# A change to a kernel

A Trainium2 kernel in raw Bass. Each change is traced through the code before it is run; then its result is given, and at the end why.

## The inputs

From the reference program:

~~~python
D_MODEL = 1024
BATCH = 1
SEQ = 256
DEPTH = 2
N_MIXERS = 2
N_A = (DEPTH + 1) // 2
N_B = DEPTH // 2
SSM_EXPAND = 2
D_INNER = SSM_EXPAND * D_MODEL
SSM_HEAD_DIM = 64
SSM_HEADS = D_INNER // SSM_HEAD_DIM
SSM_GROUPS = 8
SSM_HPG = SSM_HEADS // SSM_GROUPS
SSM_STATE = 128
CONV_K = 4
CONV_DIM = D_INNER + 2 * SSM_GROUPS * SSM_STATE
SSM_IN_DIM = D_INNER + CONV_DIM + SSM_HEADS
NORM_GROUP = D_INNER // SSM_GROUPS
CHUNK = 128
DT_MIN = 0.001
DT_MAX = 0.1
MLA_HEADS = 16
Q_LORA = 384
KV_LORA = 256
QK_NOPE = 64
QK_ROPE = 32
V_DIM = 64
QK_DIM = QK_NOPE + QK_ROPE
MLA_IN_DIM = Q_LORA + KV_LORA + QK_ROPE
ROPE_THETA = 10000.0
Q_BLOCK = 128
D_FF = 2816
EPS = 1e-6
N_A_LAYERS = DEPTH // 2
N_B_LAYERS = DEPTH - N_A_LAYERS
CONV_WIDTH = 3
N_HEADS = 8
HEAD_DIM = 64
ATT_WIDTH = N_HEADS * HEAD_DIM
RMS_EPS = 1e-6
_drawn_inputs = setup_inputs
def setup_inputs(seed=0):
    out = dict(first_inputs(seed))
    for name, value in second_inputs(seed + 1).items():
        if name != "x":
            out[name + "_2"] = value
    return out
def setup_inputs(seed=0):
    import zlib
    import numpy as np
    out = dict(_drawn_inputs(seed))
    spreads = {}
    factors = {'mla_q_a_norm': 7.234,
     'mla_kv_a_norm': 4.603,
     'mla_q_norm': 7.662,
     'mla_k_norm': 7.533,
     'norm_a_2': 3.686,
     'norm_kv_2': 8.0,
     'norm_b_2': 8.0,
     'norm_f_2': 2.858}
    for name, (base, spread) in spreads.items():
        noise = np.random.default_rng([zlib.crc32(name.encode()), seed]).standard_normal(out[name].shape)
        drawn = base * np.exp(spread * noise) if base else spread * noise
        out[name] = __import__('jax').numpy.asarray(drawn.astype(out[name].dtype))
    for name, factor in factors.items():
        out[name] = (out[name] * factor).astype(out[name].dtype)
    return out
~~~

## The kernel

This version passes the check below. Parts that the changes do not touch are left out, as marked.

~~~python
from contextlib import ExitStack
import numpy as np
import concourse.bass as bass
from concourse import mybir
P = 128
T = 256
TB = T // P
D = 1024
KD = D // P
FF = 2816
KF = FF // P
CW = 256
# ... lines 13 to 22 left out
QK = NOPE + ROPE
# ... lines 24 to 44 left out
PAIRED = (2, 4, 6, 8)
# ... lines 46 to 54 left out
def down_unit_at(order, n):
    at = order.index(n)
    return at + sum(m in PAIRED for m in order[:at])
# ... lines 58 to 71 left out
def weight_norm(u):
    def first(name):
        return sum(len(UNITS_OF[before.rstrip("0123")]) for before in PHASES[:PHASES.index(name)])
    n = u - first("stick")
    if 0 <= n < 8:
        return [(512 * k, 512 * k + 512, (NORM_KV, NORM_B)[n // 4] + 4 * (n % 2) + k) for k in range(4)]
    n = u - first("mamba") - 25
# ... lines 79 to 83 left out
MAMBA_TURNS = {"dt": 1, "acs": 1, "btok": 1, "xs": 1, "cb": 1, "y": 1, "decay": 0, "state": 0, "g": TB}
# ... lines 85 to 116 left out
def mamba_slots(n):
    found = []
    if n == 0:
        found.append(("dt", 0))
    if n == 8:
        found.append(("acs", 0))
    if n in (4, 6):
        found.append(("btok", (n - 4) // 2))
    if n in (12, 14, 16, 18):
        found.append(("xs", (n - 12) // 2))
    if n >= 21:
        found.append(("g", n - 21))
    if 12 <= n < 14 + G:
        found.append(("cb", n - 12))
    for name, first in (("y", 13), ("decay", 12), ("state", 13)):
        if 0 <= n - first < G:
            found.append((name, n - first))
    return found
# ... lines 135 to 147 left out
def program(nc, t, out):
# ... lines 149 to 153 left out
    with ctx:
        def sem(name):
            return ctx.enter_context(nc.semaphore(name))
        def sb(name, shape, dt=F32):
            return ctx.enter_context(nc.sbuf_tensor(name, shape, dt))
        def overlaid(*specs):
            with ExitStack() as inner:
                return [inner.enter_context(nc.sbuf_tensor(*s)) for s in specs]
# ... lines 162 to 166 left out
        xT_hi, xT_lo = overlaid(("xT_hi", [P, KD, T], F32R), ("xT_lo", [P, KD, T], F32R))
        _, t1, _, t2 = overlaid(("_x1", [P, 5 * T], F32), ("t1", [P, 512], F32), ("_x2", [P, 6 * T], F32),
# ... lines 169 to 183 left out
        newton, rot = overlaid(("newton", [P, 2, MH], F32), ("rot", [P, 4, HALF], F32))
# ... lines 185 to 197 left out
        hT_hi, hT_lo = overlaid(("hT_hi", [P, KF, T], F32R), ("hT_lo", [P, KF, T], F32R))
        BT, CT, Btok, conv, E, xdt, xdtd, state, dtT = overlaid(
# ... lines 200 to 202 left out
        k_tok, qT, kT = overlaid(("k_tok", [P, TB, MH, QK], F32), ("qT", [P, MH, T], F32),
                                 ("kT", [P, MH, T], F32))
        (o_tok,) = overlaid(("o_tok", [P, TB, MH * VD], F32))
        (squares,) = overlaid(("squares", [P, TB, MH, QK], F32))
        zr1, _, zn0, zr0, _, zn1 = overlaid(
# ... lines 208 to 212 left out
        sg, h, junk, xn = overlaid(("sg", [P, TB, CW], F32), ("h", [P, TB, CW], F32),
                                   ("junk", [P, D], F32), ("xn", [P, TB, D], F32))
        (sz, _, ys, xsT, off, dtv, dta, dte, dt, ea, dA, nacs, eacs, dend, gss, gms, grs, sz0) = overlaid(
# ... lines 216 to 221 left out
        (kv_tok, q_tok, proj, lss, lms, lrs, kr, rope_a, rope_b, qss, qrs, kss, krs, nbias, pinv, kcol) = overlaid(
# ... lines 223 to 228 left out
        (_, pm, _, pT) = overlaid(
            ("_kv", [P, TB, MH, NOPE + VD + 1], F32), ("pm", [P, 3, 512], F32),
            ("_q1", [P, MH, QK], F32), ("pT", [P, 2, 512], F32))
        (c_sb, g_sb, v_sb, y_sb, _, ct, ft) = overlaid(
            ("c_sb", [P, T], F32), ("g_sb", [P, T], F32), ("v_sb", [P, T], F32), ("y_sb", [P, T], F32),
            ("_xn2", [P, D + TB * D], F32), ("ct", [P, TB, 512], F32), ("ft", [P, 4, T], F32))
        (s_kT, _, s_v, s_qT, s_g, og) = overlaid(
            ("s_kT", [P, 4, T], F32), ("_xn", [P, D + TB * D], F32), ("s_v", [P, TB, AW], F32),
            ("s_qT", [P, 4, T], F32), ("s_g", [P, 4, T], F32), ("og", [P, 2, T], F32))
        (f_gain,) = overlaid(("f_gain", [P, D], F32))
# ... lines 239 to 245 stand in the diff
            ("causal", [P, P], F32), ("strict", [P, P], F32))
        sb("region_g", [P, 9024])
        def psum(name, n):
            return ctx.enter_context(nc.psum_tensor(name, [P, n, 512], F32))
        acc = psum("acc", 4)
        tr = psum("tr", 2)
        aux = psum("aux", 2)
# ... lines 253 to 255 left out
        raw_landed = [sem(f"raw_landed{i}") for i in range(RING)]
        hi_ready = sem("hi_ready")
        lo_ready = sem("lo_ready")
        unit_used = sem("unit_used")
        half_done = sem("half_done")
        t_made = sem("t_made")
# ... lines 262 to 267 stand in the diff
        acc_read = [sem(f"acc_read{i}") for i in range(4)]
        turned = sem("turned")
        turn_hi = sem("turn_hi")
        tr_read = [sem(f"tr_read{i}") for i in range(2)]
        x_landed = [[sem(f"x_landed{b}{half}") for half in range(2)] for b in range(TB)]
        norms_landed = sem("norms_landed")
# ... lines 274 to 286 left out
        dve_chain = sem("dve_chain")
# ... lines 288 to 354 left out
        def acc_free(inst, p, b, n=1):
            inst.then_inc(acc_read[2 * (p % 2) + b], n)
        def turn_done(eng, k, more=0):
            eng.wait_ge(tr_read[k % 2], k // 2 + 1 + more)
        def turn_free(inst, k):
            inst.then_inc(tr_read[k % 2], 1)
        def col(n):
            return cols[:, n // P, n % P:n % P + 1]
        def z_banks(pl, odd):
            return (acc[:, 2 * (pl % 2):2 * (pl % 2) + 2, :] if odd else tr), aux[:, odd, :]
# ... lines 365 to 401 left out
        def _(sp):
# ... lines 403 to 406 left out
            def load(u, pieces, lap=None):
                if lap is not None:
# ... lines 409 to 508 left out
        def _(pe):
# ... lines 510 to 516 left out
            def claim_turn(k, more=0):
                if k >= 2:
                    turn_done(pe, k - 2, more)
# ... lines 520 to 525 left out
            def input_turn(name, tb, half):
                src = x if unscaled(name) else xn
                if src is xn:
# ... lines 529 to 540 left out
            def first_step(unit_part):
                k = c.turn - 2
                for half in range(2):
                    turn_done(pe, k + half)
# ... lines 545 to 547 left out
                for half in range(2):
                    turn_done(pe, k + 2 + half)
                    unit_part(half, 1)
            def scaled_step(quarter, between=lambda: None):
                k = c.turn - 2
                turn_done(pe, k)
                quarter(0, 0)
                quarter(1, 0)
                turn_done(pe, k + 1)
# ... lines 557 to 561 left out
                turn_done(pe, k + 2)
                quarter(0, 1)
                quarter(1, 1)
                turn_done(pe, k + 3)
                quarter(2, 1)
                quarter(3, 1)
            def token_unit(u, p, k0, nk, kt, width, lap=0, tbs=(0, 1), source=(xT_hi, xT_lo), at=0, done=True, mark=None,
                           stride=None, first=0):
                if first:
                    pe.wait_ge(first_lo, first)
# ... lines 572 to 659 left out
            def ffn(f):
# ... lines 661 to 665 left out
                if u0 == 0:
                    k = c.turn - 2
                    def piece(u, part, tb):
                        token_unit(u, p0, 4 * u + 2 * part, 2, KD, 512, tbs=(tb,), done=part == 1 and tb == 1,
                                   at=FIRST * part, first=0 if part else u + 1)
                    turn_done(pe, k)
                    piece(0, 0, 0)
                    turn_done(pe, k + 1)
# ... lines 674 to 678 left out
                    turn_done(pe, k + 2)
                    piece(1, 0, 0)
                    turn_done(pe, k + 3)
# ... lines 682 to 706 left out
                def seven(n, u, p):
                    first, last = n == PAIRED[0], n == PAIRED[-1]
# ... lines 709 to 719 left out
                    turn_done(pe, k0 + n)
                    pe.wait_ge(s_lo_ready, f * (NC // 2) + n // 2 + 1)
                    if first and f == 0:
                        pe.wait_ge(cols_ready, len(row_tiles))
                    elif first:
                        pe.wait_ge(parts_read, f)
                    product(aux[:, 0, :], *rows(0, 0), *block(u, 0), first, last)
# ... lines 727 to 729 left out
                    product(aux[:, 1, :], *row_sum(2), *block(u + 1, 2), first, last)
                    if first:
                        claim_turn(kq)
                    inst = product(tr[:, kq % 2, :], *row_sum(1), *block(u + 1, 0), first, last)
                    if last:
                        inst.then_inc(turned, 1)
                    if first:
                        claim_turn(kp)
                    inst = product(tr[:, kp % 2, :], *row_sum(0), *block(u + 1, 1), first, last)
# ... lines 739 to 741 left out
                sum_units((hT_hi, hT_lo), KF, lambda n: turn_done(pe, k0 + n),
                          middle=lambda: h_turn(k0 + NC - 1), order=down_order(c.next), paired=seven)
            def mamba():
                pe.wait_ge(consts, 9)
                pe.wait_ge(masks_ready, 1)
                def gate_part(quarter, tb):
                    half, second = quarter // 2, quarter % 2
                    token_unit(c.unit + half, c.pair, 2 * quarter, 2, KD, 512, tbs=(tb,), at=FIRST * second,
                               done=tb == 1 and second == 1)
# ... lines 751 to 770 left out
                def small(n, only=None):
                    for name, g in mamba_slots(n):
# ... lines 773 to 800 left out
                        elif name == "xs":
# ... lines 802 to 806 left out
                            for j in range(4):
                                last = pe.transpose(aux[:, 1, j * P:(j + 1) * P], xsT[:, j, P:T], ident[:])
# ... lines 809 to 823 left out
                        elif name == "y":
                            claim_turn(k)
                            pe.wait_ge(xdt_ready, g + 1)
                            turn_done(pe, cb_turn[g])
# ... lines 828 to 834 left out
                        elif name == "state":
# ... lines 836 to 838 left out
                            pe.matmul(aux[:, 0, 0:GW], Btok[:, g, :], xdtd[:], start=True, stop=True)\
# ... lines 840 to 863 left out
                def gated_ready(n):
                    if n in (1, 2, 4):
                        small(22 + (1, 2, 4).index(n))
                    for tb in range(TB):
                        turn_done(pe, g_turn[n // 2] + tb)
                sum_units((hT_hi, hT_lo), DI // P, gated_ready)
            def mla():
# ... lines 871 to 873 left out
                def block(u, s, tb, k0, nk, first, last, width, source, at=0, stride=None):
                    pe.wait_ge(lo_ready, u + 1)
                    p, b = mla_bank(s)
                    if first:
# ... lines 878 to 880 left out
                    for kk in range(nk):
                        w = slice(kk * stride + at, kk * stride + at + width)
                        inst = product(bank(p0 + p, b)[:, 0:width], source[0][:, k0 + kk, ts], source[1][:, k0 + kk, ts],
                                       w_hi[:, u % RING, w], w_lo[:, u % RING, w],
                                       first and kk == 0, last and kk == nk - 1)
                    return inst
                both = (xT_hi, xT_lo)
                def proj_turn(tb, j):
                    acc_done(pe, p0 + mla_bank(2 * tb + j)[0], j)
                    first, n = ((0, 3), (3, 2))[j]
                    turn([(m * P, proj[:, tb, (first + m) * P:(first + m + 1) * P]) for m in range(n)],
# ... lines 892 to 900 left out
                turn_done(pe, k_in)
# ... lines 902 to 905 left out
                turn_done(pe, k_in + 1)
# ... lines 907 to 910 left out
                turn_done(pe, k_in + 2)
# ... lines 912 to 917 left out
                turn_done(pe, k_in + 3)
# ... lines 919 to 924 left out
                for tb in range(TB):
                    for j in range(2):
                        turn_done(pe, k0 + MLA_TURNS["p", tb, j])
# ... lines 928 to 941 left out
                def scores(r):
# ... lines 943 to 946 left out
                    turn_done(pe, k0 + MLA_TURNS["q", tb, h0 // 4])
                    for kb in range(tb + 1):
                        turn_done(pe, k0 + MLA_TURNS["k", kb, h0 // 4])
# ... lines 950 to 960 left out
                def values(r):
                    tb, h0, nh = mla_round(r)
                    turn_done(pe, k0 + MLA_TURNS["t", r])
                    if r >= 2:
                        pe.wait_ge(o_read, r - 1)
                    for j in range(nh):
                        for kb in range(tb + 1):
                            at = (j * (tb + 1) + kb) * P
                            last = pe.matmul(aux[:, r % 2, j * (VD + 1):(j + 1) * (VD + 1)], pT[:, r % 2, at:at + P],
# ... lines 970 to 976 left out
                def out_part(n, tb, kk):
                    u, p = u0 + 8 + n, p0 + SUM_PAIR[tb]
                    pe.wait_ge(lo_ready, u + 1)
                    turn_done(pe, k0 + MLA_TURNS["o", 4 * tb + n])
# ... lines 981 to 1191 left out
            def turn_rows(n, count):
                pe.transpose(aux[:, n == 0, n % 4 * P:n % 4 * P + count], rows[0:count, n, :],
                             ident[0:count, 0:count]).then_inc(cols_turned, 1)
            def keep_busy(n):
                for _ in range(n):
                    pe.matmul(aux[:, 0, 0:P], ident[:], ident[:], start=True, stop=True)
# ... lines 1198 to 1211 left out
        def _(act):
# ... lines 1213 to 1218 left out
            def split(u, lap=None):
# ... lines 1220 to 1223 left out
                elif lap is None:
# ... lines 1225 to 1231 left out
                if norm is None:
                    inst = act.activation(w_hi[:, u % RING, 0:n], raw[:, u % RING, 0:n], ACT.Copy)
                else:
                    for a, b, n in norm:
                        inst = act.activation(w_hi[:, u % RING, a:b], raw[:, u % RING, a:b], ACT.Copy, scale=col(n))
# ... lines 1237 to 1241 left out
            def high(dst, at, k, scale, last):
                inst = act.activation(dst, tr[:, k % 2, at:at + P], ACT.Copy, scale=scale)
                if last:
                    inst.then_inc(turn_hi, 1)
            def split_first(u, part):
# ... lines 1247 to 1251 left out
                for half in range(n):
                    at = slice(part * FIRST + half * FIRST // n, part * FIRST + (half + 1) * FIRST // n)
                    act.activation(w_hi[:, u, at], raw[:, u, at], ACT.Copy).then_inc(hi_ready if part else first_hi, 1)
# ... lines 1255 to 1268 left out
            def input_high(tb):
                for half in range(2):
                    act.wait_ge(turned, c.turn + 1)
                    if not unscaled(c.name):
                        act.activation(xT_hi[:, 4 * half:4 * half + 4, tb * P:(tb + 1) * P],
                                       heads(tr[:, c.turn % 2, :], 4), ACT.Copy).then_inc(turn_hi, 1)
# ... lines 1275 to 1317 left out
            def sums(units, parts=None):
                c.unit += units
                c.pair += 2
                if parts:
                    split_to(c.unit)
                    parts()
                split_to(c.unit + (1 if c.next in SCALED else 2))
            def ffn(f):
# ... lines 1326 to 1330 left out
                def gate(n, lap=0):
                    act.wait_ge(unit_used, lap * 4 + (u0 + 2 * n + 2))
                    for tb in range(TB):
                        act.activation(sg[:, tb, :], bank(p0 + n, tb)[:, 0:CW], ACT.Silu,
                                       scale=rstd[:, tb:tb + 1]).then_inc(gated, 1)
                def hidden_high(n, at, lap=0):
                    k = k0 + n
                    act.wait_ge(turned, lap * 2 + (k + 1))
                    act.activation(hT_hi[:, bass.ds(at, 2), :].rearrange("p f t -> p (f t)"), tr[:, k % 2, :],
                                   ACT.Copy).then_inc(turn_hi, 1)
                def row_copy(i):
                    act.wait_ge(turned, i * 2 + (k0 + 1))
                    act.activation(s_sum[:, bass.ds(i, 1), 2 * P:].rearrange("p a (b t) -> p (a b) t", b=2),
                                   heads(tr[:, k0 % 2, :], 4)[:, 1:4:2, :], ACT.Copy)
                def row_sums_high(i):
                    act.wait_ge(s_made, i + (f * (NC // 2) + 1))
                    act.activation(s_hi[:, bass.ds(i, 1), :].rearrange("p f t -> p (f t)"),
                                   s_sum[:, bass.ds(i, 1), :].rearrange("p f t -> p (f t)"), ACT.Copy)\
# ... lines 1349 to 1355 stand in the diff
                        for v in range(2):
                            split(u0 + 4 + 2 * j + v, 4 * i)
                        if j == 0:
                            row_copy(i)
                        hidden_high(j, i * 4 + 2 * j, i)
                        if j == 0:
# ... lines 1362 to 1372 left out
            def mamba():
# ... lines 1374 to 1378 left out
                for tb in range(TB):
# ... lines 1380 to 1383 left out
                    acc_free(act.activation(dtT[0:NH, tb * P:(tb + 1) * P], bank(c.pair + 1, tb)[0:NH, 0:P],
                                            ACT.Copy), c.pair + 1, tb)
# ... lines 1386 to 1389 left out
                def time_steps():
# ... lines 1391 to 1393 left out
                    link(act.activation(dte[:], dta[:], ACT.Exp, scale=-1.0))
# ... lines 1395 to 1400 left out
                def small(n):
                    slots = []
                    for name, g in mamba_slots(n):
                        slots.append((name, g, c.turn))
                        c.turn += MAMBA_TURNS[name]
                    for name, g, k in sorted(slots, key=lambda slot: slot[0] != "decay"):
                        if name == "acs":
                            act.wait_ge(turned, k + 1)
                            act.activation(eacs[:], tr[:, k % 2, NH:2 * NH], ACT.Exp)
                            act.activation(dend[:], tr[:, k % 2, (TB + 1) * P:(TB + 1) * P + NH], ACT.Exp, scale=-1.0)
                            sums = tr[:, k % 2, 0:TB * NH].rearrange("p (b n) -> p b n", b=TB)
                            act.activation(nacs[:], sums, ACT.Copy, scale=-1.0)
                            turn_free(act.activation(dtT[0:NH, :], tr[0:NH, k % 2, P:P + T], ACT.Copy), k)
                            turn_done(act, k)
                            act.dma_start(decay_rows[:, :], dtT[0:NH, :]).then_inc(sums_stored, 16)
                        elif name == "btok":
                            act.wait_ge(turned, k + 1)
                            turn_free(act.activation(Btok[:, 4 * g:4 * g + 4, :].rearrange("p g n -> p (g n)"),
                                                     tr[:, k % 2, :], ACT.Copy), k)
                        elif name == "xs":
                            act.wait_ge(turned, k + 1)
                            turn_free(act.activation(ys[:, 0, 512 * g:512 * (g + 1)], tr[:, k % 2, :], ACT.Copy), k)
                            act.wait_ge(xs_made, g + 1)
                            act.activation(ys[:, 1, 512 * g:512 * (g + 1)], aux[:, 1, :], ACT.Copy).then_inc(xs_read, 1)
# ... lines 1425 to 1435 left out
                        elif name == "state":
                            act.wait_ge(state_made, g + 1)
                            act.activation(state[:], aux[:, 0, 0:GW], ACT.Copy).then_inc(state_read, 1)
# ... lines 1439 to 1441 left out
                        elif name == "g":
                            for tb in range(TB):
                                act.wait_ge(turned, k + tb + 1)
                                act.activation(hT_hi[:, 4 * g:4 * g + 4, tb * P:(tb + 1) * P],
                                               heads(tr[:, (k + tb) % 2, :], 4), ACT.Copy).then_inc(turn_hi, 1)
                def first_tap(s):
                    act.wait_ge(unit_used, u0 + 2 * s + 2)
                    p = p0 + s
                    if s < 8:
                        if s:
                            act.wait_ge(conv_done, s)
                        for ft in range(4):
                            tile = conv_tile(s) + ft
                            act.activation(conv[:, ft, :], bank(p, ft // 2)[:, ft % 2 * T:(ft % 2 + 1) * T],
                                           ACT.Identity, scale=col(P + 3 * 32 + tile),
# ... lines 1457 to 1513 left out
            def mla():
# ... lines 1515 to 1519 left out
                def read_proj(tb, part):
# ... lines 1521 to 1528 left out
                    acc_free(act.activation(proj[:, tb, at:at + width], bank(p0 + p, b)[:, 0:width], ACT.Copy,
                                            scale=rstd[:, tb:tb + 1]), p0 + p, b)
# ... lines 1531 to 1544 left out
                def read_q(tb, n):
# ... lines 1546 to 1551 left out
                    acc_free(act.activation(q_tok[:, tb].rearrange("p h d -> p (h d)")[:, 512 * n:512 * (n + 1)],
                                            bank(p0 + p, b), ACT.Copy, scale=lrs[:, tb, 0:1]), p0 + p, b)
# ... lines 1554 to 1558 left out
                def read_kv(tb, m):
# ... lines 1560 to 1565 left out
                    acc_free(act.activation(kv_tok[:, tb, 4 * m:4 * m + 4, 0:NOPE + VD], heads(bank(p0 + p, b), 4),
                                            ACT.Copy, scale=lrs[:, tb, 1:2]), p0 + p, b)
# ... lines 1568 to 1580 left out
                def read_turn(kind, tb, quad):
# ... lines 1582 to 1584 left out
                    if kind == "q":
                        inst = act.activation(qT[0:QK, 4 * quad:4 * quad + 4, tb * P:(tb + 1) * P], src, ACT.Copy)
                    else:
                        inst = act.activation(kT[0:QK, 4 * quad:4 * quad + 4, tb * P:(tb + 1) * P], src, ACT.Copy,
                                              scale=kcol[0:QK, :])
                    turn_free(inst, k)
# ... lines 1591 to 1601 left out
                def read_weights(r):
# ... lines 1603 to 1606 left out
                    turn_free(act.activation(pT[:, r % 2, :], tr[:, k % 2, :], ACT.Copy), k)
                def out_high(n):
# ... lines 1609 to 1611 left out
                    act.activation(xT_hi[:, 2 * m:2 * m + 2, tb * P:(tb + 1) * P], heads(tr[:, k % 2, 0:2 * P], 2),
                                   ACT.Copy).then_inc(turn_hi, 1)
# ... lines 1614 to 1691 left out
            def short_conv():
                layer_input()
                for tb in range(TB):
# ... lines 1695 to 1698 left out
                    acc_free(act.activation(ct[:, tb, :], bank(c.pair, tb), ACT.Copy), c.pair, tb)
                    split_to(c.unit + 4)
                for f in range(KD + 1):
                    if f == 1:
                        k = c.turn
                        act.wait_ge(turned, k + 1)
                        turn_free(act.activation(ft[:, :, 0:P], heads(tr[:, k % 2, :], 4), ACT.Copy), k)
                        turn_done(act, k)
                        turn_done(act, k + 1)
                        c.turn += 2
                        act.activation(g_sb[:], ft[:, 3, :], ACT.Silu).then_inc(gate_ready, 1)
                    elif f:
# ... lines 1711 to 1713 left out
                        act.activation(c_sb[:], bank(p, 0)[:, T:2 * T], ACT.Copy)
                        act.activation(g_sb[:], bank(p, 1)[:, T:2 * T], ACT.Silu).then_inc(gate_ready, 1)
                    split_to(c.unit + 2 * f + 4)
                    if f:
                        act.wait_ge(y_ready, f)
                        act.activation(hT_hi[:, f - 1, :], y_sb[:], ACT.Copy).then_inc(yT_hi_ready, 1)
# ... lines 1720 to 1722 left out
            def stick():
                layer_input()
                for n in range(3):
# ... lines 1726 to 1731 left out
                    acc_free(act.activation(dst, bank(p, 0), ACT.Copy, scale=0.125 if n == 2 else 1.0), p, 0)
# ... lines 1733 to 1741 left out
                for two in range(4):
# ... lines 1743 to 1749 left out
                    if two % 2:
                        act.wait_ge(z_size, 2 * two + 2)
                        exped = act.activation(zn[two // 2][:], zn[two // 2][:], ACT.Exp, scale=-1.0)
# ... lines 1753 to 1774 left out
                def out_high(j):
                    act.wait_ge(og_ready, j + 1)
                    act.activation(xT_hi[:, j, :], og[:, j % 2, :], ACT.Copy).then_inc(oT_hi_ready, 1)
# ... lines 1778 to 1785 left out
            def rotation():
# ... lines 1787 to 1790 left out
                act.activation(causal_b[:], causal[:], ACT.Copy)
                act.activation(strict_b[:], strict[:], ACT.Copy).then_inc(masks_ready, 1)
# ... lines 1793 to 1796 left out
            act.activation(ident_b[:], ident[:], ACT.Copy)
# ... lines 1798 to 1802 left out
        def _(dve):
            c = Place()
            linked = [0]
            def note(inst):
                linked[0] += 1
                inst.then_inc(dve_chain, 1)
                return linked[0]
            def link(inst):
                dve.wait_ge(dve_chain, note(inst))
            def split(u, lap=0):
# ... lines 1813 to 1817 left out
                if u + 1 in made:
                    for at in (slice(0, 512), slice(2 * 512, 4 * 512)):
                        inst = dve.tensor_tensor(w_lo[:, u % RING, at], raw[:, u % RING, at],
                                                 w_hi[:, u % RING, at].bitcast(F32), ALU.subtract)
                elif norm is None:
                    inst = dve.tensor_tensor(w_lo[:, u % RING, 0:n], raw[:, u % RING, 0:n],
                                             w_hi[:, u % RING, 0:n].bitcast(F32), ALU.subtract)
                else:
                    for a, b, n in norm:
                        inst = dve.scalar_tensor_tensor(w_lo[:, u % RING, a:b], raw[:, u % RING, a:b], col(n),
                                                        w_hi[:, u % RING, a:b].bitcast(F32), ALU.mult, ALU.subtract)
# ... lines 1829 to 1841 left out
            def split_half(u, half):
                at = slice(half * UNIT // 2, (half + 1) * UNIT // 2)
                dve.wait_ge(hi_ready, u + 1)
                inst = dve.tensor_tensor(w_lo[:, u % RING, at], raw[:, u % RING, at], w_hi[:, u % RING, at].bitcast(F32),
                                         ALU.subtract)
# ... lines 1847 to 1849 left out
            def low(dst, hi, at, k, scale, last):
                inst = dve.scalar_tensor_tensor(dst, tr[:, k % 2, at:at + P], scale, hi.bitcast(F32),
                                                ALU.mult, ALU.subtract)
                if last:
                    turn_free(inst, k)
            def input_low(name, tb, halves=(0, 1)):
                for half in halves:
                    c.high += 1
                    dve.wait_ge(turn_hi, c.high)
                    if not unscaled(name):
                        at = (slice(None), slice(4 * half, 4 * half + 4), slice(tb * P, (tb + 1) * P))
                        turn_free(dve.tensor_tensor(xT_lo[at], heads(tr[:, c.turn % 2, :], 4), xT_hi[at].bitcast(F32),
                                                    ALU.subtract), c.turn)
# ... lines 1863 to 1900 left out
            def last_sums(scale):
                for n, (tb, nh) in enumerate(((0, 0), (0, 1), (1, 0), (1, 1))):
# ... lines 1903 to 1906 left out
                    xs = x[:, tb, 512 * nh:512 * (nh + 1)]
                    acc_free(dve.scalar_tensor_tensor(xs, bank(c.pair + tb, nh), scale, xs, ALU.mult, ALU.add),
                             c.pair + tb, nh)
                    if n >= 2:
                        result(n - 2)
            def sums(units, scale, parts=None):
                c.unit += units
                c.sums += 1
# ... lines 1915 to 1928 stand in the diff
                if c.next == "end":
                    last_sums(scale)
                else:
                    dve.wait_ge(half_done, c.sums)
                    add(0, 0)
# ... lines 1934 to 1952 left out
            def ffn(f):
# ... lines 1954 to 1964 left out
                def hidden_low(n, at, lap=0):
                    k = k0 + n
                    dve.wait_ge(turn_hi, lap * 2 + (h0 + n + 1))
                    turn_free(dve.tensor_tensor(
                        hT_lo[:, bass.ds(at, 2), :].rearrange("p f t -> p (f t)"), tr[:, k % 2, :],
                        hT_hi[:, bass.ds(at, 2), :].rearrange("p f t -> p (f t)").bitcast(F32), ALU.subtract), k)
                def row_sums(i):
# ... lines 1972 to 1975 left out
                    dve.tensor_tensor(s[0], blocks[:, 0:2, :], s[4], ALU.subtract).then_inc(s_chain, 1)
                    dve.wait_ge(s_chain, i * 2 + (f * (NC // 2) * 2 + 1))
                    dve.tensor_tensor(s[2], s[1], blocks[:, 0:1, :], ALU.subtract).then_inc(s_chain, 1)
                    dve.wait_ge(s_chain, i * 2 + (f * (NC // 2) * 2 + 2))
                    dve.tensor_tensor(s[3], blocks[:, 2:3, :], s[2], ALU.add).then_inc(s_made, 1)
                def row_sums_low(i):
                    dve.wait_ge(s_hi_ready, i + (f * (NC // 2) + 1))
                    low, full, high = (v[:, bass.ds(i, 1), :].rearrange("p f t -> p (f t)") for v in (s_lo, s_sum, s_hi))
                    dve.tensor_tensor(low, full, high.bitcast(F32), ALU.subtract).then_inc(s_lo_ready, 1)
# ... lines 1985 to 2010 stand in the diff
                        for v in range(2):
                            split(u0 + 4 + 2 * j + v, 4 * i)
                        if j == 0:
                            row_sums(i)
                        hidden_low(j, i * 4 + 2 * j, i)
# ... lines 2016 to 2029 left out
                sums(DOWN, 0.5, add_parts)
            def mamba():
# ... lines 2032 to 2036 left out
                def time_steps(k):
# ... lines 2038 to 2041 left out
                    turn_free(inst, k)
                    turn_done(dve, k)
# ... lines 2044 to 2050 left out
                def small(n, conv_step=None):
                    for name, g in mamba_slots(n):
                        k = c.turn
                        c.turn += MAMBA_TURNS[name]
                        if name == "dt":
                            dt_turn.append(k)
                        elif name == "cb":
                            cb_turn[0] = k
                            dve.wait_ge(turned, k + 1)
                            if g >= 2:
                                if g == 2:
                                    turn_done(dve, acs_turn[0])
# ... lines 2063 to 2065 left out
                            if g >= G:
                                turn_free(inst, k)
                                turn_done(dve, k)
                            elif g >= 2:
                                dve.wait_ge(dve_chain, note(inst))
# ... lines 2071 to 2076 left out
                            if conv_step is not None:
                                taps(conv_step, 0)
                        elif name == "decay":
# ... lines 2080 to 2085 left out
                            turn_free(inst, k)
                        elif name == "y":
                            dve.wait_ge(turned, k + 1)
                            v = ys[:, :, g * GW:(g + 1) * GW]
                            turn_free(dve.tensor_tensor(v, tr[:, k % 2, :].rearrange("p (b c) -> p b c", b=TB), v,
                                                        ALU.add), k)
                            if conv_step is not None:
# ... lines 2093 to 2101 left out
                        elif name == "g":
                            for tb in range(TB):
# ... lines 2104 to 2106 left out
                                turn_free(dve.tensor_tensor(hT_lo[at], heads(tr[:, (k + tb) % 2, :], 4),
                                                            hT_hi[at].bitcast(F32), ALU.subtract), k + tb)
                            if g == 0:
                                split_to(u0 + 24)
                def taps(s, b):
                    p = p0 + s
                    last = {}
                    for tap in (2, 1, 0):
                        for ft in (2 * b, 2 * b + 1):
                            if tap == 2:
                                dve.wait_ge(tap_ready, 4 * s + 2 * b + 2)
                            else:
                                dve.wait_ge(dve_chain, last[ft])
# ... lines 2120 to 2124 left out
                            if tap:
                                last[ft] = note(inst)
# ... lines 2127 to 2163 left out
            def mla():
# ... lines 2165 to 2219 left out
                def read_turn(kind, tb, quad):
# ... lines 2221 to 2228 left out
                    turn_free(inst, k)
# ... lines 2230 to 2235 left out
                def read_weights(r):
# ... lines 2237 to 2240 left out
                    turn_free(dve.tensor_copy(pT[:, r % 2, :], tr[:, k % 2, :]), k)
                def out_norm(r):
                    tb, h0, nh = mla_round(r)
                    dve.wait_ge(o_ready, r + 1)
                    o = heads(aux[:, r % 2, 0:nh * (VD + 1)], nh)
# ... lines 2246 to 2249 left out
                def out_low(n):
# ... lines 2251 to 2255 left out
                    turn_free(dve.tensor_tensor(xT_lo[at], heads(tr[:, k % 2, 0:2 * P], 2), xT_hi[at].bitcast(F32),
                                                ALU.subtract), k)
                def residual(tb):
                    p = p0 + SUM_PAIR[tb]
                    for nh in range(2):
                        xs = x[:, tb, 512 * nh:512 * (nh + 1)]
                        acc_free(dve.tensor_tensor(xs, bank(p, nh), xs, ALU.add), p, nh, 1 if tb else 5)
# ... lines 2263 to 2334 left out
            def short_conv():
                layer_input()
                split_to(c.unit + 4)
                for f in range(KD + 1):
                    if f:
                        p = c.pair + f - 1
                        if f == 1:
                            k = c.turn
                            dve.wait_ge(turned, k + 2)
                            turn_free(dve.tensor_copy(ft[:, :, P:T], heads(tr[:, (k + 1) % 2, :], 4)), k + 1)
                            c.turn += 2
                            dve.wait_ge(gate_ready, f)
                            turn_done(dve, k)
                            turn_done(dve, k + 1)
# ... lines 2349 to 2365 left out
                    if f:
                        dve.wait_ge(yT_hi_ready, f)
                        dve.tensor_tensor(hT_lo[:, f - 1, :], y_sb[:], hT_hi[:, f - 1, :].bitcast(F32), ALU.subtract)\
# ... lines 2369 to 2372 left out
            def stick():
# ... lines 2374 to 2409 left out
                for j in range(SH // 2):
# ... lines 2411 to 2418 left out
                    inst = dve.tensor_tensor(xT_lo[:, j, :], og[:, j % 2, :], xT_hi[:, j, :].bitcast(F32), ALU.subtract)
# ... lines 2420 to 2425 left out
            def copy_columns(n, count):
                dve.wait_ge(cols_turned, n + 1)
                dve.tensor_copy(cols[:, n, 0:count], aux[:, n == 0, n % 4 * P:n % 4 * P + count]).then_inc(cols_ready, 1)
# ... lines 2429 to 2444 left out
            def split_first(u, part):
                n = 2 if (u, part) == (0, 0) else 1
                for half in range(n):
# ... lines 2448 to 2452 left out
                    inst = dve.tensor_tensor(w_lo[:, u, at], raw[:, u, at], w_hi[:, u, at].bitcast(F32), ALU.subtract)
# ... lines 2454 to 2474 left out
        def _(pool):
# ... lines 2476 to 2522 left out
            def mamba():
                norm(by_half=(0, 1))
                c.turn += 4
                def small(n):
                    for name, g in mamba_slots(n):
                        k = c.turn
                        c.turn += MAMBA_TURNS[name]
                        if name == "xs":
# ... lines 2531 to 2533 left out
                        elif name == "y":
                            turn_done(pool, xs_turn[g // 2])
# ... lines 2536 to 2562 left out
                for n in range(22):
                    if n == 11:
                        segments(0)
                    small(n)
                    if 12 <= n < 11 + G:
                        segments(n - 11)
# ... lines 2569 to 2574 stand in the diff
                pool.wait_ge(small_landed, SMALLS)
                pool.wait_ge(rope_act, 1)
                g1 = q_gain[:, NOPE:NOPE + HALF].unsqueeze(1).to_broadcast([P, TB, HALF])
                g2 = q_gain[:, NOPE + HALF:].unsqueeze(1).to_broadcast([P, TB, HALF])
                for table, at, v, w in ((rope_a, 0, cos, g1), (rope_a, HALF, cos, g2),
                                        (rope_b, 0, sin, g2), (rope_b, HALF, sin, g1)):
# ... lines 2581 to 2585 left out
                for tb in range(TB):
# ... lines 2587 to 2601 left out
                    pool.tensor_tensor(x1, rot[:, 0, :], rot[:, 1, :], ALU.subtract)
                    link(pool.tensor_tensor(x2, rot[:, 2, :], rot[:, 3, :], ALU.add))
                def rotate(tb):
# ... lines 2605 to 2617 left out
                    pool.tensor_tensor(q[:, :, 0:HALF], r1[:, :, 0:HALF], r2[:, :, 0:HALF], ALU.subtract)
# ... lines 2619 to 2625 left out
                    link(pool.tensor_copy(k_tok[:, tb, :, NOPE:], kr[:, tb, :].unsqueeze(1).to_broadcast([P, MH, ROPE])))
                for tb in range(TB):
                    pool.wait_ge(k_rooted, tb + 1)
                    for quad in range(4):
                        hs = slice(4 * quad, 4 * quad + 4)
                        pool.tensor_tensor(k_tok[:, tb, hs, 0:NOPE], kv_tok[:, tb, hs, 0:NOPE],
# ... lines 2632 to 2637 stand in the diff
                norm(by_half=(0, 1))
                norm(by_half=(1,))
            run = {"mamba": mamba, "mla": mla, "conv": short_conv, "stick": stick}
            for name in c.layers():
                if name[:3] == "ffn":
                    norm()
# ... lines 2644 to 2649 stand in the diff
       "ssm_conv_b", "ssm_dt_bias", "ssm_a_log", "ssm_d", "ssm_norm_w", "ssm_w_out", "mla_w_in",
       "mla_q_a_norm", "mla_kv_a_norm", "mla_w_q_b", "mla_w_kv_b", "mla_q_norm", "mla_k_norm", "mla_w_out",
       "norm_a_2", "w_in_a_2", "conv_a_2", "w_out_a_2", "norm_kv_2", "w_kv_2", "norm_b_2", "w_in_b_2",
       "w_out_b_2", "norm_f_2"]
def kernel(**inputs):
# ... lines 2655 to 2666 left out
~~~

## The check

Each version is built for the chip and then run in the instruction-level simulator with its race detector on. The run must end, and the outputs must be finite and agree with the reference within bounds. A version can fail by a data race, a semaphore race, a deadlock, NaN or inf, wrong values, a read of memory that it has not written, or a refusal by the build. The simulator fills memory that was never written with NaN and refuses most reads of bytes that still belong to an earlier tile. The race detector takes semaphore waits and drains, with what follows from them, as order. Queue order serves between TensorE's matmuls and transposes, except in the row-tile case below; on another engine it does not order a compute instruction's write after an earlier compute instruction's read, whatever the distance. It also counts as data races, when nothing orders them, two engines on one PSUM bank and 32-partition quadrant, reads included; two matmuls from different row tiles of one tiling mode into one bank and quadrant; and two Pool instructions in which different Q7 cores both read or both write the same 16 partitions, the cores being counted from each operand's start partition. A wait on an engine's compute instruction covers its earlier compute instructions. Most reads of SBUF or PSUM bytes last written under another tensor's name are refused, padding included.

## Change 1, to the kernel above

~~~diff
--- before.py
+++ after.py
@@ -239,7 +239,7 @@
         _, s_hi, s_lo = overlaid(("_s1", [P, 22 * P], F32), ("s_hi", [P, NC // 2, 4 * P], F32R),
                                  ("s_lo", [P, NC // 2, 4 * P], F32R))
         _, s_sum = overlaid(("_s2", [P, 22 * P + NC // 2 * 4 * P], F32), ("s_sum", [P, NC // 2, 4 * P], F32))
-        (part_sum,) = overlaid(("part_sum", [P, 4, 512], F32))
+        _, part_sum = overlaid(("_s3", [P, 42 * P], F32), ("part_sum", [P, 4, 512], F32))
         _, in_gain = overlaid(("_g1", [P, 8000], F32), ("in_gain", [P, D], F32))
         (_, rows, causal, strict) = overlaid(
             ("_junk2", [P, 2 * D], F32), ("rows", [P, 4, P], F32),
@@ -262,6 +262,8 @@
         s_chain = sem("s_chain")
         s_made = sem("s_made")
         parts_copied = sem("parts_copied")
+        part_made = sem("part_made")
+        part_added = sem("part_added")
         s_hi_ready = sem("s_hi_ready")
         s_lo_ready = sem("s_lo_ready")
         parts_read = sem("parts_read")
@@ -1349,7 +1351,7 @@
                         .then_inc(s_hi_ready, 1)
                 def copy_part():
                     act.wait_ge(turned, c.turn - 1)
-                    act.activation(part_sum[:, 0, :], aux[:, 0, :], ACT.Copy).then_inc(parts_copied, 1)
+                    act.activation(part_sum[:, 0, :], aux[:, 0, :], ACT.Copy, scale=0.5).then_inc(parts_copied, 1)
                 with act.Fori(0, NC // 2) as i:
                     for j in range(2):
                         gate(j, i)
@@ -1915,14 +1917,17 @@
                 if c.sums == 1:
                     for landed_x in x_landed[0] + x_landed[1]:
                         dve.wait_ge(landed_x, 16)
+                added = None
                 if parts:
                     split_to(c.unit)
-                    parts()
+                    added = parts()
                     if c.next not in SCALED:
                         split_to(c.unit + 1)
                 else:
                     split_to(c.unit + (1 if c.next in SCALED else 2))
                 def add(tb, nh):
+                    if added:
+                        added(tb, nh)
                     xs = x[:, tb, 512 * nh:512 * (nh + 1)]
                     acc_free(dve.scalar_tensor_tensor(xs, bank(c.pair + tb, nh), scale, xs, ALU.mult, ALU.add),
                              c.pair + tb, nh)
@@ -1985,26 +1990,23 @@
                 def add_parts():
                     k = c.turn - 2
                     p6, q5, p7 = aux[:, 1, :], tr[:, k % 2, :], tr[:, (k + 1) % 2, :]
-                    def half(v, tb, nh):
-                        xs = x[:, tb, 512 * nh:512 * (nh + 1)]
-                        return dve.scalar_tensor_tensor(xs, v, 0.5, xs, ALU.mult, ALU.add)
+                    v, d, w, e = (part_sum[:, n, :] for n in range(4))
+                    x11 = x[:, 0, 0:512]
                     dve.wait_ge(turned, k + 2)
                     dve.wait_ge(parts_copied, f + 1)
-                    v, w, d, e = (part_sum[:, n, :] for n in range(4))
-                    half(v, 0, 0)
-                    first = note(dve.tensor_tensor(v, p6, v, ALU.add))
-                    dve.wait_ge(dve_chain, first)
-                    second = note(dve.tensor_tensor(w, p7, v, ALU.add))
-                    third = note(dve.tensor_tensor(d, q5, v, ALU.subtract))
-                    dve.wait_ge(dve_chain, second)
-                    turn_free(half(w, 1, 0), k + 1)
-                    fourth = note(dve.tensor_tensor(e, q5, w, ALU.subtract))
-                    dve.wait_ge(dve_chain, third)
-                    turn_free(half(d, 0, 1), k)
-                    dve.wait_ge(dve_chain, fourth)
-                    inst = half(e, 1, 1)
-                    inst.then_inc(parts_read, 1)
+                    corner = note(dve.tensor_tensor(x11, x11, v, ALU.add))
+                    dve.scalar_tensor_tensor(v, p6, 0.5, v, ALU.mult, ALU.add).then_inc(parts_read, 1)
                     dve.wait_ge(parts_read, f + 1)
+                    dve.scalar_tensor_tensor(d, q5, 0.5, v, ALU.mult, ALU.subtract).then_inc(part_made, 1)
+                    turn_free(dve.scalar_tensor_tensor(w, p7, 0.5, v, ALU.mult, ALU.add), k + 1)
+                    turn_done(dve, k + 1)
+                    turn_free(dve.scalar_tensor_tensor(e, q5, 0.5, w, ALU.mult, ALU.subtract), k)
+                    def added(tb, nh):
+                        if (tb, nh) == (0, 0):
+                            dve.wait_ge(dve_chain, corner)
+                        else:
+                            dve.wait_ge(part_added, 3 * f + 2 * tb + nh)
+                    return added
                 with dve.Fori(0, NC // 2) as i:
                     for j in range(2):
                         hidden(j, i)
@@ -2569,6 +2571,7 @@
                     if n >= 18 and n < 21:
                         gated_norm(n - 18)
                 gated_norm(3)
+                c.turn += sum(MAMBA_TURNS[name] for n in range(22, 25) for name, g in mamba_slots(n))
             def mla():
                 norm()
                 p0 = sum({"ffn": NC + 2, "mam": 15}[name[:3]] for name in PHASES[:PHASES.index("mla")])
@@ -2632,6 +2635,15 @@
                                            krs[:, tb, hs].unsqueeze(2).to_broadcast([P, 4, NOPE]), ALU.mult)\
                             .then_inc(k_scaled, 1)
                 c.turn += 4 + len(MLA_TURNS)
+            def add_parts(f):
+                d, w, e = (part_sum[:, n, :] for n in (1, 2, 3))
+                for tb, nh, part in ((0, 1, d), (1, 0, w), (1, 1, e)):
+                    if part is d:
+                        pool.wait_ge(part_made, f + 1)
+                    else:
+                        turn_done(pool, c.turn - 1 if part is w else c.turn - 2)
+                    xs = x[:, tb, 512 * nh:512 * (nh + 1)]
+                    pool.tensor_tensor(xs, xs, part, ALU.add).then_inc(part_added, 1)
             def short_conv():
                 norm(by_half=(0, 1))
             def stick():
@@ -2644,6 +2656,7 @@
                     if name == "ffn0":
                         small_loads()
                     c.turn += 4 + NC + 2
+                    add_parts(int(name[3]))
                 else:
                     run[name]()
 INS = ["x", "positions", "norm_w", "ffn_w_gate", "ffn_w_up", "ffn_w_down", "ssm_w_in", "ssm_conv_w",
~~~

### Trace

1. The hunks, in order.
- Layout: `part_sum` [P,4,512] moves from the region base to offset 42P floats (P=128).
- Semaphores: `part_made` and `part_added` are new.
- ACT `copy_part`: `part_sum[:,0]` becomes 0.5·aux[0].
- DVE `sums`: `parts()` may return `added`, which `add(tb, nh)` calls.
- DVE `add_parts`: v, d, w, e are slots 0 to 3. It touches aux[1], both tr banks, x(0,0), `parts_read`, `part_made` and `tr_read`.
- Pool `mamba`: `c.turn` gains the slots of n=22..24.
- Pool `add_parts(f)`: three adds into x, with `part_added`.
- Pool main loop: `add_parts(int(name[3]))` is called after the ffn turn count.

2. Layout. NC = 2816/256 = 11 (CW=256), so NC//2 = 5. `s_hi` is 22P..42P and `s_lo` is 42P..62P. `s_sum` follows 22P+20P, so it is also 42P..62P. `part_sum` is 16P wide: v 42–46P, d 46–50P, w 50–54P, e 54–58P. These are the bytes of `s_lo` and `s_sum` indices 0 to 3. Index 4 at 58–62P is untouched. `region_g` is 9024 floats = 70.5P, so the tensor fits.

3. Can ACT write v while PE still reads `s_lo`? `copy_part` waits `turned >= c.turn - 1`, so one product, `tr[:, kp % 2, :]` of the last pair, may still run. That pair is n=8, and its wait is `f * (NC // 2) + n // 2 + 1` = 5f+5, the count of index 4. The index follows from the producer, where iteration i writes `bass.ds(i, 1)`. Index 4 is disjoint from v. Products of n=2, 4, 6 precede the increment on PE, where MATMULs complete in order. Closed by the disjoint index.

4. Can DVE write d, w or e too early? It first waits `dve.wait_ge(turned, k + 2)`, so both final products are finished. Index 0 was written by DVE's `row_sums_low`. The PE wait on `s_lo_ready` for a later index covers it, and `turned` carries it to ACT. Every slot is written as `part_sum` before it is read: v by ACT, d, w, e by DVE. No read meets the names `s_lo` or `s_sum`.

5. Arithmetic. The old values were v'=p6+v, d=q5-v', w=p7+v', e=q5-w, each halved at the add. Now v starts as 0.5·aux[0], v' = 0.5·p6+v, d = 0.5·q5-v', w = 0.5·p7+v', e = 0.5·q5-w. Targets remain v→(0,0), d→(0,1), w→(1,0), e→(1,1). `x11` uses the unmodified v, as `half(v, 0, 0)` did. Each `scalar_tensor_tensor` of DVE's `add_parts` has one PSUM tensor and one SBUF tensor, within the Trainium skill's PSUM page rule of at most one PSUM input on VectorE. The Pool adds use SBUF only, as that page requires.

6. DVE read after write. The v' write increments `parts_read`, and `dve.wait_ge(parts_read, f + 1)` stands before d and w. e reads w, and `turn_done(dve, k + 1)` stands between them. The Trainium skill's VectorE page warns that the pipeline DRAIN does not make such a read safe; these two waits supply the order.

7. DVE write after read. `corner` reads v, and the next instruction overwrites v with no wait between. Is this a new race? The removed text had `half(v, 0, 0)` followed directly by `tensor_tensor(v, p6, v, ALU.add)`: the same bytes, engine and distance. That version passes the detector, so the pair is not a hazard introduced here. Read literally, the detector's rule about a write after an earlier read would flag it in both versions. Some doubt stays.

8. PSUM release. Both d and e read tr[k%2], and only e frees it. d is earlier on DVE, so the wait on e covers it. w frees k+1 after its only reader. `parts_read` now rises on the v' instruction, the last reader of aux[1]. aux[0] was read by ACT, and DVE waited `parts_copied` first. PE's `pe.wait_ge(parts_read, f)` therefore still covers both aux banks.

9. Pool turn numbers. Does `turn_done(pool, c.turn - 1)` name DVE's k+1? Pool's mamba loop runs n=0..21. For n=22, 23, 24 `mamba_slots` yields only g=1, 2, 3 with TB=2 turns each: cb ends at n=21, y and state at 20, decay at 19. The added line supplies those 6. Pool mamba adds 4 inputs, mla adds `4 + len(MLA_TURNS)`, ffn adds 4+11+2=17. So after ffn0 and ffn1, c.turn-2 and c.turn-1 are the q5 and p7 turns. Conv and stick add no turns on Pool. The mla dictionary keyed only by "ffn" and "mam" shows they do not precede mla. The four ffn phases take f=0 to 3. The full phase list is left out.

10. `part_added` values. For f=0 Pool reaches 1, 2, 3 after (0,1), (1,0), (1,1). DVE waits 3f+2tb+nh = 1, 2, 3. For f=1 both give 4, 5, 6. (0,0) waits on `corner` instead. Every DVE add to x(tb,nh) thus follows Pool's write to it.

11. Pool reading d, w, e. d waits `part_made >= f+1`. w waits for k+1, and e for k. The increments are on the writing instructions. `tr_read` only grows, and later turns must claim the bank after these frees, so another turn's increment cannot meet the wait early.

12. Pool writing x while someone reads it. PE's layer-input reads precede `turned`, which DVE awaited before `part_made`. ACT's reads precede `parts_copied`. The gates use `rstd` as a scale, so the preceding normalisation is complete in that chain. The bodies of `norm` are left out.

13. Are w and e overwritten by the next phase while Pool reads them? Pool issues its adds before the next `norm()`, and DVE's add of (1,1) waits for the e add. In conv `ft` lies at 40–48P, and in stick `s_qT` lies there too; both follow projections that need the new x. In ffn1, `s_sum` is rewritten only after the new layer input. In mla `proj` may reach e's bytes, but `read_proj` scales by `rstd`. No printed path writes early, though the producer of `rstd` is not shown.

14. Deadlock. Pool waits only on DVE's `add_parts`, which waits on PE and ACT and never on `part_added`. `added` runs afterwards. `last_sums` does not call `added`, but it serves `c.next == "end"`. By step 9 conv and stick follow mla, so ffn1 would end the run only if they stood before it, which the key lookup forbids. No cycle is found.

15. Weighing. Counts, arithmetic and operand rules close. The riskiest new access is ACT's write of v over `s_lo` index 0 while the last product runs; that product uses index 4, which is disjoint from v. Remaining doubt lies in the unprinted `norm` and in step 7's pair. The forecast is a pass.

Verdict before the run: it passes the check (chance of passing: 81 in 100).

### Result

The version passed the check. It also gave the right result on a Trainium2 chip.

## Why change 1 passed

A near version failed with a data race:

~~~text
RaceCondition: Single-core race (core 0)
READ(part_sum) without proper synchronization with prior op WRITE(part_sum) which is DVE instruction #504, but this READ is only synchronized with DVE instructions through #503.
Prior Instruction I-9161 : DVE TensorScalarPtr out=[dt.float32@part_sum_set+1024:[[2048, 128], [1, 512]]] in=[dt.float32@tr_set+512:[[1024, 128], [1, 512]], 0.5, dt.float32@part_sum_set:[[2048, 128], [1, 512]]] op0=AluOpType.mult reverse0=False op1=AluOpType.add reverse1=False apply_transpose=False is_tensor_scalar_addr=False is_scalar_tensor_tensor=True is_tensor_tensor_scan=False negate_second_output=False  update:S[tr_read1]++1
[cut]
~~~

From that version to this one:

~~~diff
--- before.py
+++ after.py
@@ -2572,4 +2572,5 @@
                         gated_norm(n - 18)
                 gated_norm(3)
+                c.turn += sum(MAMBA_TURNS[name] for n in range(22, 25) for name, g in mamba_slots(n))
             def mla():
                 norm()
~~~

The easiest place to break is Pool's count of transpose turns. Pool orders its reads of w and e only by `turn_done(pool, c.turn - 1 if part is w else c.turn - 2)`, so its `c.turn` must equal DVE's. Pool's mamba loop is `for n in range(22)`, while the slots for n = 22, 23, 24 still hold ("g", 1), ("g", 2), ("g", 3). Each is worth TB = 2 turns. The line `c.turn += sum(MAMBA_TURNS[name] for n in range(22, 25) ...)` adds those 6.

The near version lacks only that line. Its count is 6 low; the parity stays right, so Pool waits on the right semaphore at a value 3 too low.

The message fits. DVE #504 writes `part_sum_set+1024`, slot 2 (w), from `tr_set+512` and updates `tr_read1`, which is the w instruction. The unordered read is likely Pool's add of w: the report cuts off the reader, but DVE's own read of w stands behind `turn_done(dve, k + 1)`. "Through #503" matches d, the instruction just before, which `part_made` covers.

The rule, a read needs synchronization that covers its writer, comes from the message. The overlay of v on `s_lo` index 0 holds because the last product uses index 4.

The trace in hindsight. The forecast was right. Step 9 decided it: it recounted the 6 missing turns, and step 11 tied w and e to those waits. One inference is incomplete. Step 14 says conv and stick before ffn1 is something "which the key lookup forbids"; the lookup `{"ffn": NC + 2, "mam": 15}[name[:3]]` only covers phases before mla, so this holds only where ffn1 too stands before mla. The phase order is left out. Step 7's doubt is settled for the simulator: `corner` reading v just before v is rewritten is not reported. Steps 12 and 13 rested on the left-out `norm` and on an unprinted producer of `rstd`; the pass shows no race there in the simulator, and the separate chip run gave the right result.

To carry over. When an engine starts to wait on a counter computed from its own copy of shared build-time state, recount that copy over every earlier phase, including loop trips this engine skips.
